# A change to a kernel

A Trainium2 kernel in Tile. Each change is traced through the code before it is run; then its result is given, and at the end why.

## The inputs

From the reference program:

~~~python
D_MODEL = 1024
BATCH = 1
SEQ = 256
DEPTH = 2
BRANCH_W = 512
N_BRANCH = 3
D_FF = 2816
MACARON_W = 0.5
EPS = 1e-6
NEG_INF = -1e30
GM_GROUPS = 4
GM_CH = BRANCH_W // GM_GROUPS
GM_CHUNK = 128
NSA_HEADS = 8
NSA_KV_GROUPS = 2
NSA_HPG = NSA_HEADS // NSA_KV_GROUPS
HEAD_DIM = 64
ROT_DIM = HEAD_DIM // 4
ROPE_THETA = 500000.0
CMP_BLOCK = 32
CMP_STRIDE = 16
CMP_HIDDEN = 2 * HEAD_DIM
SLC_BLOCK = 64
SLC_TOPK = 16
WINDOW = 512
NSA_QCHUNK = 64
FORCE_SCORE = 1e4
CONV_W = 3
A_COLS = 2 * BRANCH_W
Q_COLS = NSA_HEADS * HEAD_DIM
KV_COLS = 6 * NSA_KV_GROUPS * HEAD_DIM
NG_COLS = 3 * NSA_HEADS
C_COLS = 3 * BRANCH_W
IN_COLS = A_COLS + Q_COLS + KV_COLS + NG_COLS + C_COLS
IN_SPLITS = (A_COLS, A_COLS + Q_COLS, A_COLS + Q_COLS + KV_COLS,
             A_COLS + Q_COLS + KV_COLS + NG_COLS)
kernel_name = "hybrid_gmlp_nsa_shortconv_macaron"
_first_inputs = setup_inputs
_narrow_inputs = setup_inputs
~~~

The reference program's inputs, by name, type and shape:

~~~text
x: float32 [1, 256, 1024]
c: float32 [1, 1024]
mod_w: float32 [2, 1024, 9216]
mod_b: float32 [2, 9216]
norm_g: float32 [2, 6, 1024]
ffn_w13: float32 [2, 2, 1024, 5632]
ffn_w2: float32 [2, 2, 2816, 1024]
w_in: float32 [2, 1024, 3864]
gm_ln_g: float32 [2, 512]
gm_ln_b: float32 [2, 512]
gm_ws: float32 [2, 4, 128, 128]
gm_bs: float32 [2, 4, 128]
cmp_pe: float32 [2, 2, 32, 64]
cmp_w1: float32 [2, 2, 2048, 128]
cmp_w2: float32 [2, 2, 128, 64]
conv_w: float32 [2, 3, 512]
w_branch: float32 [2, 3, 512, 1024]
w_gate: float32 [2, 1024, 3072]
w_out: float32 [2, 1024, 1024]
~~~

## The kernel

This version passes the check below. Parts that the changes do not touch are left out, as marked.

~~~python
from collections import deque
from contextlib import ExitStack
import concourse.bass as bass
import concourse.tile as tile
from concourse import mybir
from concourse._compat import with_exitstack
from concourse.masks import make_identity
F32 = mybir.dt.float32
F32R = mybir.dt.float32r
BF16 = mybir.dt.bfloat16
AF = mybir.ActivationFunctionType
ALU = mybir.AluOpType
AX = mybir.AxisListType
PSUM = bass.MemoryType.PSUM
L = 2
S = 256
D = 1024
FF = 2816
P = 128
NT = 2
NCH = FF // 256
EPS = 1e-6
NEG = -1e30
GELU_C = 0.035677408136300125
GELU_K = 22.363860002236387
RAW_BUFS = 3
UNIT_BUFS = 8
HOLD_CH = 4
HOLD_END = 2
OUT_END = 4
OUT_AT = 3
S4 = 14
F1 = 3
F2 = (5, 6)
LAG = 2
PEND_AT = 4
MSTEP0 = (0, 1, 2, 4, 1, 2, 1, 2)
MSTEP = (2, 2, 1, 1, 1, 1, 1, 1, 1)
AFTER = (0, 0, 2, 3, 4, 5, 6, 6)
N0 = 4
S2 = 9
MIX_STEP = (2, 1, 1, 1, 0, 0, 0, 0, 1, 2, 2, 2)
N_PAIRS = L * (2 * 33 + 40 + 36)
def consts():
# ... lines 45 to 47 left out
    inv = (1.0 / (500000.0 ** (np.arange(0, 16, 2, dtype=np.float32) / 16.0))).astype(np.float32)
    ang = (pos[:, None] * inv[None, :]).astype(np.float32)
    cos, sin = np.cos(ang).astype(np.float32), np.sin(ang).astype(np.float32)
    cos16 = np.concatenate([cos, cos], 1).reshape(NT, P, 16).transpose(1, 0, 2)
    sin16 = np.concatenate([sin, sin], 1).reshape(NT, P, 16).transpose(1, 0, 2)
    q = np.arange(P)
    diag = np.where(q[None, :] <= q[:, None], 0.0, NEG).astype(np.float32)
    t = np.arange(S).reshape(NT, P).T
    end = np.arange(15) * 16 + 31
    ok = end[None, None, :] <= t[:, :, None]
    cbias = np.where(ok, 0.0, NEG).astype(np.float32)
    cone = ok.astype(np.float32)
    o["rope"] = np.concatenate([cos16.reshape(P, 32), sin16.reshape(P, 32)], 1)
    own = (np.arange(P)[:, None] // 15 == np.arange(8)[None, :]).astype(np.float32)
    o["mask"] = np.concatenate([diag, cbias.reshape(P, 30), cone.reshape(P, 30), own], 1)
    return o
@with_exitstack
def trunk(ctx: ExitStack, tc: tile.TileContext, order, x_in, c_in, wst, smalls, gmws, ng_rows, modb, lnrows, rope_c, mask_c, out):
    nc = tc.nc
    E = ctx.enter_context
    cp = E(tc.tile_pool(name="cp", bufs=1))
    rawp = E(tc.tile_pool(name="rawp", bufs=RAW_BUFS))
    wp = E(tc.tile_pool(name="wp", bufs=UNIT_BUFS))
    sp = E(tc.tile_pool(name="sp", bufs=1))
    ps_y = E(tc.tile_pool(name="ps_y", bufs=4, space=PSUM))
    ps_m = E(tc.tile_pool(name="ps_m", bufs=2, space=PSUM))
    ps_t = E(tc.tile_pool(name="ps_t", bufs=2, space=PSUM))
    V, A, G, T = nc.vector, nc.scalar, nc.gpsimd, nc.tensor
    def s4(name, shape=(P, NT, 512), dt=F32):
        return sp.tile(list(shape), dt, name=name, tag="s4", bufs=S4)
    def s2(name, shape=(P, NT, 256), dt=F32):
        return sp.tile(list(shape), dt, name=name, tag="s2", bufs=S2)
    def yt_tile(name, shape, dt=F32R):
        return sp.tile(list(shape), dt, name=name, tag="s4", bufs=S4)
    def sm(name, shape, bufs=4):
        return sp.tile(list(shape), F32, name=name, tag=name, bufs=bufs)
    def y_tile(name, n=2):
        return [ps_y.tile([P, 512], F32, name=name, tag="y") for _ in range(n)]
    def m_tile(name):
        return ps_m.tile([P, 512], F32, name=name, tag="m")
    def t_tile(name):
        return ps_t.tile([P, 512], F32, name=name, tag="t")
    sizes = [("cT", 8), ("ngT", L * 3 * 8), ("mbT", L * 6 * 8), ("conv", L * 12), ("pe", L * 32), ("bs", L * 4), ("cw2", L * 256)]
    tot = sum(n for _, n in sizes)
    sml = cp.tile([P, tot], F32, name="sml")
    early = 8 + L * 3 * 8 + L * 6 * 8
    crow1 = s4("crow1", (1, D))
    nc.sync.dma_start(crow1, c_in)
    nc.sync.dma_start(sml[:, :early], smalls[:, :early])
    view, at = {}, 0
    for n, w in sizes:
        view[n] = sml[:, at : at + w]
        at += w
    x_t = [cp.tile([P, D], F32, name=f"x{t}") for t in range(NT)]
    rope = cp.tile([P, 2, NT, 16], F32, name="rope")
    mask = cp.tile([P, 196], F32, name="mask")
    ident = cp.tile([P, P], F32, name="ident")
    make_identity(nc, ident)
    ones_r = cp.tile([P, P], F32R, name="ones_r")
    G.memset(ones_r.bitcast(F32), 1.0)
    mhalf = cp.tile([P, 16], F32, name="mhalf")
    G.memset(mhalf, -0.5)
    kcB = cp.tile([P, 2, 30], F32, name="kcB")
    G.memset(kcB, 0.0)
    cact = cp.tile([P, 8], F32, name="cact")
    cth = cp.tile([P, 8], F32, name="cth")
    A.activation(cth, view["cT"], AF.Tanh, scale=0.5)
    V.scalar_tensor_tensor(out=cact, in0=cth, scalar=1.0, in1=view["cT"], op0=ALU.add, op1=ALU.mult)
    V.tensor_scalar(cact, cact, 0.5, None, op0=ALU.mult)
    crow2 = s4("crow2", (1, D))
    A.activation(crow2, crow1, AF.Tanh, scale=0.5)
    V.scalar_tensor_tensor(out=crow2, in0=crow2, scalar=1.0, in1=crow1, op0=ALU.add, op1=ALU.mult)
    V.tensor_scalar(crow2, crow2, 0.5, None, op0=ALU.mult)
    crow = cp.tile([P, D], F32, name="crow")
    for h in range(2):
        pt = t_tile("crow")
        T.matmul(pt, lhsT=ones_r[0:1].bitcast(F32), rhs=crow2[:, h * 512 : (h + 1) * 512], start=True, stop=True)
        A.activation(crow[:, h * 512 : (h + 1) * 512], pt, AF.Copy)
    def load(desc, cols=2048):
        i = len(order)
        order.append(desc)
        raw = rawp.tile([P, 2048], F32, name="raw", tag="raw")
        nc.sync.dma_start(raw[:, :cols], wst[i, :, :cols])
        return raw
    def units(desc, width=1024):
        raw = load(desc, 2 * width)
        res = []
        for u in range(2):
            hi = wp.tile([P, 1024], F32R, name="hi", tag="hi")
            lo = wp.tile([P, 1024], F32R, name="lo", tag="lo")
            src = raw[:, u * width : (u + 1) * width]
            A.activation(hi[:, :width], src, AF.Copy)
            V.tensor_tensor(lo[:, :width], src, hi[:, :width].bitcast(F32), ALU.subtract)
            res.append((hi, lo))
        return res
    def mm3(o, xh, xl, wh, wl, start, stop):
        T.matmul(o, lhsT=xh, rhs=wh, start=start, stop=False)
        T.matmul(o, lhsT=xh, rhs=wl, start=False, stop=False)
        T.matmul(o, lhsT=xl, rhs=wh, start=False, stop=stop)
    def rows(ap2, n):
        return bass.AP(tensor=ap2.tensor, offset=ap2.offset, ap=[[0, P], [1, n]])
    mods = {}
    def mod_cols(l, i):
        raw_c = cp.tile([P, 8, 2], F32, name="mraw", tag="mraw", bufs=2)
        o = cp.tile([P, 8, 2], F32, name="mcol", tag="mcol", bufs=2)
        mods[(l, i)] = o
        mb = view["mbT"][:, (l * 3 + i) * 16 : (l * 3 + i + 1) * 16].rearrange("p (j k) -> p k j", j=2)
        for k in range(8):
# ... lines 156 to 161 left out
            if k < 7:
                yield
        if not (l == 0 and i == 0):
            V.tensor_tensor(o, raw_c, mb, ALU.add)
            V.scalar_tensor_tensor(out=o[:, :, 1], in0=o[:, :, 1], scalar=1.0, in1=view["ngT"][:, (l * 3 + i) * 8 : (l * 3 + i + 1) * 8], op0=ALU.add, op1=ALU.mult)
        yield
    def mod_gate(l, i):
        acc = s4("acc", (P, D))
        G.memset(acc, 0.0)
        G.dma_start(acc[0:1, :], modb[l, 3 * i + 2])
        for h in range(4):
# ... lines 173 to 176 left out
            if h < 3:
                yield
        o = cp.tile([P, D], F32, name="gate", tag="gate", bufs=1)
        nc.sync.dma_start(o, rows(ng_rows[l, i], D))
        ah, al = s4("ah", (P, D), F32R), s4("al", (P, D), F32R)
        A.activation(ah, acc, AF.Copy)
        V.tensor_tensor(al, acc, ah.bitcast(F32), ALU.subtract)
        yield
        for h in range(2):
            pt = t_tile("modg")
            hs = slice(h * 512, (h + 1) * 512)
            T.matmul(pt, lhsT=ones_r, rhs=ah[:, hs], start=True, stop=False)
            T.matmul(pt, lhsT=ones_r, rhs=al[:, hs], start=False, stop=True)
            V.scalar_tensor_tensor(out=o[:, hs], in0=pt, scalar=1.0 if i == 1 else 0.5, in1=o[:, hs], op0=ALU.mult, op1=ALU.mult)
        mods[(l, i, "g")] = o
        yield
    jobs = deque()
    def mod_step(n=1):
        for _ in range(n):
            while jobs:
                try:
                    next(jobs[0])
                    break
                except StopIteration:
                    jobs.popleft()
    def mod_all():
        while jobs:
            mod_step()
    def rstd(name, ss, n):
        v = sm(name + "v", [P, 2])
        V.tensor_scalar(v[:, 0:1], ss[:, 0:1], 1.0 / n, EPS, op0=ALU.mult, op1=ALU.add)
        V.scalar_tensor_tensor(out=v[:, 1:2], in0=ss[:, 1:2], scalar=1.0 / n, in1=v[:, 0:1], op0=ALU.mult, op1=ALU.add)
        r = sm(name + "r", [P, 1])
        G.tensor_tensor(r, v[:, 1:2], mhalf[:, 0:1], ALU.pow)
        return r
    def square(src, ss):
        j = cp.tile([P, 512], BF16, name="junk", tag="junk", bufs=2)
        A.activation(j, src, AF.Square, accum_out=ss)
    halves = [slice(0, 512), slice(512, 1024)]
    def post(t, y, g):
        ss = sm("ssy", [P, 2])
        u = s4("u", (P, D))
        for i, h in enumerate(halves):
            square(y[i], ss[:, i : i + 1])
            if i == 0:
                V.tensor_tensor(u[:, h], y[i], g[:, h], ALU.mult)
        r = rstd("ry", ss, D)
        V.tensor_tensor(u[:, h], y[i], g[:, h], ALU.mult)
        for h in halves:
            V.scalar_tensor_tensor(out=x_t[t][:, h], in0=u[:, h], scalar=r, in1=x_t[t][:, h], op0=ALU.mult, op1=ALU.add)
    def norm(t):
        ss = sm("ssx", [P, 2])
        for i, h in enumerate(halves):
            square(x_t[t][:, h], ss[:, i : i + 1])
        r = rstd("rx", ss, D)
        xn = s4("xn", (P, D))
        for h in halves:
            V.tensor_scalar(xn[:, h], x_t[t][:, h], r, None, op0=ALU.mult)
        return xn
    def modulate(t, xn, hT, mc):
        h32 = s4("h32", (P, 8, P))
        for hh in range(2):
            pt = t_tile("xT")
            for i in range(4):
                k = 4 * hh + i
# ... lines 242 to 252 left out
    def hT_tiles():
        return [cp.tile([P, 8, S], F32R, name=f"hT{i}", tag=f"hT{i}", bufs=1) for i in range(2)]
    def proj_steps(o, t, hT, us, width, kpu=2):
        n = len(us) * kpu
        for k in range(n):
            hi, lo = us[k // kpu]
            c = (k % kpu) * width
            ts = slice(t * P, (t + 1) * P)
            mm3(o, hT[0][:, k, ts], hT[1][:, k, ts], hi[:, c : c + width], lo[:, c : c + width], k == 0, k == n - 1)
            yield
    def proj(*args):
        for _ in proj_steps(*args):
            pass
# ... lines 266 to 285 left out
    def first_two(ps, us, widths, hT, pend):
        for t in range(NT):
            for i in range(2):
                for k, _ in enumerate(proj_steps(ps(i, t), t, hT, us[i], widths[i])):
                    if t == 0 and i == 1 and k == PEND_AT:
                        pend()
    def ffn(l, f, hT, pend, nxt):
        hid = {}
        def chunk_units(j):
            return units(("w13", l, f, j, 0)) + units(("w13", l, f, j, 1))
        def gate_t(t, pm, st):
            if t == 0:
                st["h"] = s2("ht")
            h = st["h"][:, t]
            A.activation(h, pm[:, :256], AF.Tanh, scale=0.5)
            V.scalar_tensor_tensor(out=h, in0=h, scalar=1.0, in1=pm[:, :256], op0=ALU.add, op1=ALU.mult)
            V.tensor_tensor(h, h, pm[:, 256:], ALU.mult)
        def chunk_end(j):
            pt = t_tile("hT")
            for t in range(NT):
                for k in range(2):
                    T.transpose(out=pt[:, k * S + t * P : k * S + (t + 1) * P], in_=st[j]["h"][:, t, k * P : (k + 1) * P], identity=ident)
            o = s4("hid", (P, 2, 512), F32R)
            A.activation(o[:, 0], pt, AF.Copy, scale=0.5)
            V.scalar_tensor_tensor(out=o[:, 1], in0=pt, scalar=0.5, in1=o[:, 0].bitcast(F32), op0=ALU.mult, op1=ALU.subtract)
            hid[j] = o
        y = [None, None]
        w2 = {}
        def down_t(js, t):
            if js[0] == 0:
                y[t] = y_tile("yf")
            for n, ns in enumerate(halves):
                for j in js:
                    for k in range(2):
                        kt = 2 * j + k
                        hi, lo = w2[j][k]
                        c = slice(k * S + t * P, k * S + (t + 1) * P)
                        mm3(y[t][n], hid[j][:, 0, c], hid[j][:, 1, c], hi[:, ns], lo[:, ns], kt == 0, kt == 2 * NCH - 1)
        def down(j):
            w2[j] = units(("w2", l, f, j))
            for t in range(NT):
                down_t([j], t)
# ... lines 328 to 365 left out
        def ps(i, t):
            if (i, t) == (0, 1):
                gate_t(0, pms[0, 0], st[0])
            if (i, t) == (1, 1):
                gate_t(0, pms[1, 0], st[1])
            pms[i, t] = m_tile("gu")
            return pms[i, t]
# ... lines 373 to 382 left out
        for j in range(n0, NCH):
# ... lines 384 to 394 left out
            if j - 1 < first_held:
                down(j - 1)
            mod_step(MSTEP0[j - n0] if l + f == 0 else MSTEP[j - 2])
        mod_all()
        for j in range(first_held, NCH):
            w2[j] = units(("w2", l, f, j))
        def held(t, part):
            if part == 0:
                down_t([first_held], t)
                if t == 0:
                    chunk_end(NCH - 1)
                for j in range(first_held + 1, NCH - HOLD_END):
                    down_t([j], t)
            else:
                down_t(range(NCH - HOLD_END, NCH), t)
        return finish(held, y, mods[(l, 2 * f, "g")], nxt)
    def transposed(src, name):
        for h in range(2):
            pt = t_tile(name)
            for i in range(2):
                for t in range(NT):
                    T.transpose(out=pt[:, i * S + t * P : i * S + (t + 1) * P], in_=src[:, t, (2 * h + i) * P : (2 * h + i + 1) * P], identity=ident)
            yield h, pt.rearrange("p (a b) -> p a b", a=2)
    def mixing(l, hT, pend, nxt):
        def in_units(lo_c, n):
            return units(("in", l, ((lo_c, n),), 0)) + units(("in", l, ((lo_c, n),), 1))
        def chunk_steps(evac, us, name, width=512, src=None, kpu=2, ts=range(NT)):
            for t, o in zip(ts, y_tile(name, len(ts))):
                yield from proj_steps(o[:, :width], t, src or hT, us, width, kpu)
                evac(t, o)
        def gelu2(o, xx, p):
            A.activation(p, xx, AF.Square)
            V.scalar_tensor_tensor(out=p, in0=p, scalar=GELU_K, in1=xx, op0=ALU.add, op1=ALU.mult)
            A.activation(p, p, AF.Tanh, scale=GELU_C)
            V.scalar_tensor_tensor(out=o, in0=p, scalar=1.0, in1=xx, op0=ALU.add, op1=ALU.mult)
        KV = 1024 + 512
# ... lines 431 to 434 left out
        cB = (kv[1], kv[3], kv[5])
        merged, rest = [None, None], []
        def bulk():
            def run(us, name, evac, hooks, **kw):
                for k, _ in enumerate(chunk_steps(evac, us, name, **kw)):
                    if k in hooks:
                        hooks[k]()
                    yield
            h2 = s4("h2")
            yield from run(in_units(C0 + 512, 512), "cg", lambda t, p: A.activation(h2[:, t], p, AF.Copy), {})
            yield from run(in_units(C0 + 1024, 512), "xt", lambda t, p: V.tensor_tensor(h2[:, t], h2[:, t], p, ALU.mult), {})
            mod_step(MIX_STEP[4])
            h2T, cv = s4("h2T", (P, 4, S)), s4("cv", (P, 4, S))
            def conv():
                for h, pt in transposed(h2, "h2t"):
                    A.activation(h2T[:, 2 * h : 2 * h + 2], pt, AF.Copy)
                for k in range(4):
                    w = [view["conv"][:, (l * 4 + k) * 3 + i : (l * 4 + k) * 3 + i + 1] for i in range(3)]
                    V.tensor_scalar(cv[:, k], h2T[:, k], w[2], None, op0=ALU.mult)
                    V.scalar_tensor_tensor(out=cv[:, k, 1:], in0=h2T[:, k, : S - 1], scalar=w[1], in1=cv[:, k, 1:], op0=ALU.mult, op1=ALU.add)
                    V.scalar_tensor_tensor(out=cv[:, k, 2:], in0=h2T[:, k, : S - 2], scalar=w[0], in1=cv[:, k, 2:], op0=ALU.mult, op1=ALU.add)
            bg = s4("bg")
            yield from run(in_units(C0, 512), "bg", lambda t, p: A.activation(bg[:, t], p, AF.Copy), {6: conv})
            yT[2] = [s4("yTc", (P, 4, S), F32R) for _ in range(2)]
            def gated():
                for h, pt in transposed(bg, "bgt"):
                    hs = slice(2 * h, 2 * h + 2)
                    V.tensor_tensor(cv[:, hs], cv[:, hs], pt, ALU.mult)
                    A.activation(yT[2][0][:, hs], cv[:, hs], AF.Copy)
                    V.tensor_tensor(yT[2][1][:, hs], cv[:, hs], yT[2][0][:, hs].bitcast(F32), ALU.subtract)
            mod_step(MIX_STEP[5])
            ws = s2("ws", (P, 4, P))
            nc.sync.dma_start(ws, gmws[l])
            G.affine_select(out=ws, in_=ws, pattern=[[0, 4], [1, P]], compare_op=ALU.is_ge, fill=0.0, base=0, channel_multiplier=-1)
            wsh, wsl = s2("wsh", (P, 4, P), F32R), s2("wsl", (P, 4, P), F32R)
            A.activation(wsh, ws, AF.Copy)
            V.tensor_tensor(wsl, ws, wsh.bitcast(F32), ALU.subtract)
            ln = s4("ln", (P, 2, 512))
            nc.sync.dma_start(ln.rearrange("p a b -> p (a b)"), rows(lnrows[l], 1024))
            v2, vh, vl = s4("v2"), s4("vh", dt=F32R), s4("vl", dt=F32R)
            def normed(t, p):
                o = v2[:, t]
                gelu2(o, p, o)
                st, mv = sm("bst", [P, 6], bufs=2), sm("mv", [P, 2], bufs=2)
                V.bn_stats(out=st, in_=o)
                V.bn_aggr(out=mv, in_=st)
                vr = sm("lnr", [P, 1], bufs=2)
                V.tensor_scalar(vr, mv[:, 1:2], 0.25, EPS, op0=ALU.mult, op1=ALU.add)
                G.tensor_tensor(vr, vr, mhalf[:, 0:1], ALU.pow)
                V.tensor_scalar(vr, vr, 0.5, None, op0=ALU.mult)
                V.tensor_scalar(o, o, mv[:, 0:1], vr, op0=ALU.subtract, op1=ALU.mult)
                V.tensor_tensor(o, o, ln[:, 0], ALU.mult)
                V.tensor_tensor(o, o, ln[:, 1], ALU.add)
                A.activation(vh[:, t], o, AF.Copy)
                V.tensor_tensor(vl[:, t], o, vh[:, t].bitcast(F32), ALU.subtract)
            yield from run(in_units(512, 512), "v", normed, {6: gated})
            mod_step(MIX_STEP[6])
            u2, gp = s4("u2"), s4("gp")
            yield from run(in_units(0, 512), "u", lambda t, p: gelu2(u2[:, t], p, gp[:, t]), {})
            mod_step(MIX_STEP[7])
            ya = s4("ya")
            yT[0] = [s4("yTa", (P, 4, S), F32R) for _ in range(2)]
            def spatial():
                sv = [p.rearrange("p (b n c) -> p b n c", b=2, n=2)[:, i] for p in y_tile("sv") for i in range(2)]
                for g in range(4):
                    gs = slice(g * P, (g + 1) * P)
                    mm3(sv[g], wsh[:, g], wsl[:, g], vh[:, :, gs], vl[:, :, gs], True, True)
                for g in range(4):
                    gs = slice(g * P, (g + 1) * P)
                    V.scalar_tensor_tensor(out=ya[:, :, gs], in0=sv[g], scalar=view["bs"][:, l * 4 + g : l * 4 + g + 1], in1=u2[:, :, gs], op0=ALU.add, op1=ALU.mult)
            def spatial_t():
                for h, pt in transposed(ya, "yat"):
                    hs = slice(2 * h, 2 * h + 2)
                    A.activation(yT[0][0][:, hs], pt, AF.Copy, scale=0.5)
                    V.scalar_tensor_tensor(out=yT[0][1][:, hs], in0=pt, scalar=0.5, in1=yT[0][0][:, hs].bitcast(F32), op0=ALU.mult, op1=ALU.subtract)
            def gate(b, n, hooks):
                th = s4("th")
                us = units(("gate", l, b, n, 0)) + units(("gate", l, b, n, 1))
                yield from run(us, "gt", lambda t, p: A.activation(th[:, t], p, AF.Tanh, scale=0.5), hooks)
                return th
            def branch(b, n, th, first, hooks, ts=range(NT)):
                if first:
                    merged[n] = th
                def add(t, p):
                    V.scalar_tensor_tensor(out=th[:, t], in0=th[:, t], scalar=1.0, in1=p, op0=ALU.add, op1=ALU.mult)
                    if not first:
                        V.tensor_tensor(merged[n][:, t], merged[n][:, t], th[:, t], ALU.add)
                us = units(("br", l, b, n))
                yield from run(us, "br", add, hooks, src=yT[b], ts=ts)
                if len(ts) < NT:
                    rest.append(chunk_steps(add, us, "br", src=yT[b], ts=(1,)))
            th = yield from gate(2, 0, {10: spatial})
            yield from branch(2, 0, th, True, {4: spatial_t})
            mod_step(MIX_STEP[8])
            for i, (b, n) in enumerate(((2, 1), (0, 0), (0, 1))):
                th = yield from gate(b, n, {})
                yield from branch(b, n, th, b == 2, {})
                mod_step(MIX_STEP[9 + i])
            ths = []
            for n in range(2):
                th = yield from gate(1, n, {})
                ths.append(th)
            mod_all()
            yield "b"
            yield from branch(1, 0, ths[0], False, {})
            yield from branch(1, 1, ths[1], False, {1: lambda: merged_t(0, 0), 3: lambda: merged_t(0, 1)}, (0,))
        fg = bulk()
        at_b = []
        def fill(n):
            for _ in range(n):
                if at_b:
                    return
                if next(fg) == "b":
                    at_b.append(1)
        uA = units(("in", l, cA, 0), 816) + units(("in", l, cA, 1), 816)
        uq = in_units(1024, 512)
        p_a, p_q = y_tile("kva"), y_tile("q")
        first_two(lambda i, t: (p_a, p_q)[i][t][:, : (408, 512)[i]], (uA, uq), (408, 512), hT, pend)
        mod_step(MIX_STEP[0])
        def twice(o, src, n):
            A.activation(o, src.rearrange("p (b d) -> p b d", d=64).unsqueeze(2).to_broadcast([P, n, 2, 64]), AF.Copy)
        krot = s4("krot", (P, NT, 4, 2, 64))
        kvc = s4("kvc", (P, NT, 4, 2, 64))
        sg = sm("sg", [P, NT, 8, 3], bufs=1)
        for t in range(NT):
            twice(krot[:, t], p_a[t][:, 0:256], 4)
            twice(kvc[:, t, 0:2], p_a[t][:, 256:384], 2)
            A.activation(sg[:, t].rearrange("p h b -> p (h b)"), p_a[t][:, 384:408], AF.Tanh, scale=0.5)
        V.tensor_scalar(sg, sg, 0.5, 0.5, op0=ALU.mult, op1=ALU.add)
        qraw = s4("qraw", (P, NT, 8, 64))
        for t in range(NT):
            A.activation(qraw[:, t].rearrange("p h d -> p (h d)"), p_q[t], AF.Copy)
        uB = units(("in", l, cB, 0), 768) + units(("in", l, cB, 1), 768)
        qT = s4("qT", (P, 4, S))
        kTh, kTl = s4("kTh", (P, 4, S), F32R), s4("kTl", (P, 4, S), F32R)
        kc2 = s4("kc2", (P, 4, S))
        G.memset(kTl[64:128].bitcast(F32), 0.0)
        def query_t():
            for h, pt in transposed(qraw.rearrange("p t h d -> p t (h d)"), "qt"):
                A.activation(qT[:, 2 * h : 2 * h + 2], pt, AF.Copy)
        def rotate(buf):
            mc, ms = s2("mc", (P, NT, 8, 16)), s2("ms", (P, NT, 8, 16))
            cs = [rope[:, i].unsqueeze(2).to_broadcast([P, NT, 8, 16]) for i in range(2)]
            V.tensor_tensor(mc, buf[:, :, :, 0:16], cs[0], ALU.mult)
            V.tensor_tensor(ms, buf[:, :, :, 0:16], cs[1], ALU.mult)
            V.tensor_tensor(buf[:, :, :, 0:8], mc[:, :, :, 0:8], ms[:, :, :, 8:16], ALU.subtract)
            V.tensor_tensor(buf[:, :, :, 8:16], mc[:, :, :, 8:16], ms[:, :, :, 0:8], ALU.add)
        def key_t(src, h):
            pt = t_tile("kt")
            p3 = pt.rearrange("p (a b) -> p a b", a=2)
            for i in range(2):
                for t in range(NT):
                    T.transpose(out=p3[:, i, t * P : (t + 1) * P], in_=src[:, t, 2 * h + i].rearrange("p a d -> p (a d)"), identity=ident)
            hs = slice(2 * h, 2 * h + 2)
            if src is krot:
                A.activation(kTh[:, hs], p3, AF.Copy)
                V.tensor_tensor(kTl[0:64, hs], p3[0:64], kTh[0:64, hs].bitcast(F32), ALU.subtract)
            else:
                A.activation(kc2[0:64, hs], p3[0:64], AF.Copy)
                A.activation(kc2[64:128, hs, 0 : S - 1], p3[64:128, :, 1:S], AF.Copy)
        def split_q(t):
            qhl = s4("qhl", (P, 8, 2, 64), F32R)
            A.activation(qhl[:, :, 0], qraw[:, t], AF.Copy)
            V.tensor_tensor(qhl[:, :, 1], qraw[:, t], qhl[:, :, 0].bitcast(F32), ALU.subtract)
            return qhl
        def query_hl(qhl):
            o = s4("qhT", (P, 8, P), F32R)
            for h in range(2):
                pt = t_tile("qht")
                for i in range(4):
                    T.transpose(out=pt[:, i * P : (i + 1) * P], in_=qhl[:, 4 * h + i].rearrange("p a d -> p (a d)").bitcast(F32), identity=ident)
                A.activation(o[:, 4 * h : 4 * h + 4].rearrange("p h q -> p (h q)"), pt, AF.Copy)
            return o
        vd = s4("vd", (P, NT, 4, 2, 64), F32R)
        def keys(t, p):
            twice(kvc[:, t, 2:4], p[:, 0:128], 2)
            pv = p[:, 128:384].rearrange("p (n d) -> p n d", n=4)
            A.activation(vd[:, t, :, 0], pv, AF.Copy)
            V.tensor_tensor(vd[:, t, :, 1], pv, vd[:, t, :, 0].bitcast(F32), ALU.subtract)
        rotate(krot.rearrange("p t h i d -> p t (h i) d"))
        for k, _ in enumerate(chunk_steps(keys, uB, "kvb", 384)):
            if k == 3:
                query_t()
                rotate(qraw)
                mod_step(MIX_STEP[1])
            if k == 6:
                key_t(kvc, 0)
            if k == 9:
                key_t(krot, 0)
                mod_step(MIX_STEP[2])
            if k == 12:
                key_t(krot, 1)
        mod_step(MIX_STEP[3])
        qhl = split_q(0)
        w1s = [load(("cw1", l, kind)) for kind in range(2)]
        fill(F1)
        key_t(kvc, 1)
        qhT = [query_hl(qhl), None]
        vc = sp.tile([120, 2, 64], F32R, name="vc", tag="vc", bufs=1)
        hid = []
        for kind in range(2):
            w1 = w1s[kind]
            blk = s2("blk", (P, 16, 2, 15))
            src = kc2[:, 2 * kind]
            src = bass.AP(tensor=src.tensor, offset=src.offset, ap=[src.ap[0], [2, 16], [S, 2], [16, 15]])
            pe = view["pe"][:, (l * 2 + kind) * 16 : (l * 2 + kind + 1) * 16]
            pe = pe.unsqueeze(2).unsqueeze(3).to_broadcast([P, 16, 2, 15])
            V.tensor_tensor(blk, src, pe, ALU.add)
            if kind == 1:
                fill(F1)
            ph = m_tile("ph")
            for k in range(16):
                T.matmul(ph[:30, :P], lhsT=blk[:, k].rearrange("p g n -> p (g n)"), rhs=w1[:, k * P : (k + 1) * P], start=k == 0, stop=k == 15)
            gg, g2 = sm("cgp", [30, P], bufs=1), sm("cg2", [30, P], bufs=2)
            gelu2(g2, ph[:30, :P], gg)
            hid.append(g2)
        qhl = split_q(1)
        fill(F1)
        h30 = []
        for g2 in hid:
            pg = t_tile("pg")
            T.transpose(out=pg[:, :30], in_=g2, identity=ident[:30, :30])
            x = sm("h30", [P, 30], bufs=2)
            A.activation(x, pg[:, :30], AF.Copy)
            h30.append(x)
        fill(F1)
        w2 = [view["cw2"][:, (l * 2 + kind) * P : (l * 2 + kind + 1) * P] for kind in range(2)]
        po = t_tile("po")
        T.matmul(po[:, :30], lhsT=w2[0], rhs=h30[0], start=True, stop=True)
        for i in range(2):
            rs = slice(64 * i, 64 * i + 64)
            A.activation(kcB[rs, :, 15 * i : 15 * i + 15], po[rs, :30].rearrange("p (g n) -> p g n", g=2), AF.Copy, scale=0.5)
        h120 = s2("h120", (P, 2, 4, 15))
        A.activation(h120, h30[1].rearrange("p (g n) -> p g n", g=2).unsqueeze(2).to_broadcast([P, 2, 4, 15]), AF.Copy)
        po = t_tile("po")
        T.matmul(po[0:120, :64], lhsT=h120.rearrange("p g h n -> p (g h n)"), rhs=w2[1][:, :64], start=True, stop=True)
        A.activation(vc[:, 0], po[0:120, :64], AF.Copy, scale=0.5)
        V.scalar_tensor_tensor(out=vc[:, 1], in0=po[0:120, :64], scalar=0.5, in1=vc[:, 0].bitcast(F32), op0=ALU.mult, op1=ALU.subtract)
        fill(F1)
        pcv = m_tile("pc")[:, :240].rearrange("p (t h n) -> p t h n", t=NT, h=8)
        for t in range(NT):
            for hp in range(4):
                T.matmul(pcv[:, t, 2 * hp : 2 * hp + 2].rearrange("p h n -> p (h n)"), lhsT=qT[:, hp, t * P : (t + 1) * P], rhs=kcB[:, hp // 2], start=True, stop=True)
        pc = sm("pcs", [P, NT, 8, 15], bufs=1)
        cbias = mask[:, 128:158].rearrange("p (t n) -> p t n", t=NT)
        cone = mask[:, 158:188].rearrange("p (t n) -> p t n", t=NT)
        for t in range(NT):
            V.scalar_tensor_tensor(out=pc[:, t], in0=pcv[:, t], scalar=0.125, in1=cbias[:, t : t + 1].to_broadcast([P, 8, 15]), op0=ALU.mult, op1=ALU.add)
        cmx = sm("cmx", [P, NT, 8], bufs=1)
        V.tensor_reduce(cmx, pc, axis=AX.X, op=ALU.max)
        V.tensor_tensor(pc, pc, cmx.unsqueeze(3).to_broadcast([P, NT, 8, 15]), ALU.subtract)
        A.activation(pc, pc, AF.Exp)
        csum = sm("csum", [P, NT, 8], bufs=1)
        V.tensor_reduce(csum, pc, axis=AX.X, op=ALU.add)
        V.tensor_tensor(pc, pc, cone.unsqueeze(2).to_broadcast([P, NT, 8, 15]), ALU.mult)
# ... lines 690 to 692 left out
        yT[1] = [s4("yTb", (P, 4, S), F32R) for _ in range(2)]
        khv = kTh.rearrange("p (b g) n -> p b g n", b=2)
        klv = kTl.rearrange("p (b g) n -> p b g n", b=2)
        pcs, pTs, prs = {}, {}, {}
        def scores(t, h):
            g, nk = h // 4, (t + 1) * P
            sc = m_tile("sc")[:, : 2 * nk].rearrange("p (b n) -> p b n", b=2)
            T.matmul(sc, lhsT=qhT[t][:, h], rhs=khv[:, :, g, :nk], start=True, stop=False)
            T.matmul(sc, lhsT=qhT[t][:, h], rhs=klv[:, :, g, :nk], start=False, stop=True)
            dg = sc[:, :, t * P : nk]
            V.tensor_tensor(dg, dg, mask[:, 0:128].unsqueeze(1).to_broadcast([P, 2, P]), ALU.add)
            mx, nsum = sm("mx", [P, 2]), sm("nsum", [P, 2])
            V.tensor_reduce(mx, sc, axis=AX.X, op=ALU.max)
            V.tensor_scalar(mx, mx, -0.125, None, op0=ALU.mult)
            pr = s2("pr", (P, 2, nk))
            for br in range(2):
                A.activation(pr[:, br], sc[:, br], AF.Exp, scale=0.125, bias=mx[:, br : br + 1], accum_out=nsum[:, br : br + 1])
            V.reciprocal(nsum, nsum)
            V.tensor_tensor(nsum, nsum, sg[:, t, h, 1:3], ALU.mult)
            V.tensor_scalar(pr[:, 0], pr[:, 0], nsum[:, 0:1], None, op0=ALU.mult)
            A.activation(pr[:, 1], pr[:, 1], AF.Copy, scale=nsum[:, 1:2])
            prs[t, h] = pr
        def weights_t(t, h):
            nk = (t + 1) * P
            if h % 2 == 0:
                pTs[t, h // 2] = [s4("pT", (P, 2 * (t + 1), 2, P), F32R) for _ in range(2)]
            pT = pTs[t, h // 2]
            tp = t_tile("pt")
            prf = prs.pop((t, h)).rearrange("p b n -> p (b n)")
            for n in range(2 * (t + 1)):
                T.transpose(out=tp[:, n * P : (n + 1) * P], in_=prf[:, n * P : (n + 1) * P], identity=ident)
            src = tp[:, : 2 * nk].rearrange("p (n q) -> p n q", q=P)
            A.activation(pT[0][:, :, h % 2], src, AF.Copy)
            V.tensor_tensor(pT[1][:, :, h % 2], src, pT[0][:, :, h % 2].bitcast(F32), ALU.subtract)
        def cmp_t(t):
            tp = t_tile("pct")[0:120, :P]
            T.transpose(out=tp, in_=pc[:, t].rearrange("p h n -> p (h n)"), identity=ident)
            w = s2("cw", (P, 2, P), F32R)[0:120]
            A.activation(w[:, 0], tp, AF.Copy)
            V.tensor_tensor(w[:, 1], tp, w[:, 0].bitcast(F32), ALU.subtract)
            own = mask[0:120, 188:196].unsqueeze(2).to_broadcast([120, 8, P])
            o = [s4("pcw", (P, 8, P), F32R)[0:120] for _ in range(2)]
            for i, x in enumerate(o):
                V.tensor_tensor(x, w[:, i].bitcast(F32).unsqueeze(1).to_broadcast([120, 8, P]), own, ALU.mult)
            pcs[t] = o
        def values(t, hp):
            g, nb = hp // 2, t + 1
            po = m_tile("pv")[:, :256]
            hs = slice(2 * hp, 2 * hp + 2)
            pT = pTs.pop((t, hp))
            pairs = [(vc, [x[:, hs].rearrange("p h q -> p (h q)") for x in pcs[t]])]
            for n in range(2 * nb):
                br, kt = n // nb, n % nb
                pairs.append((vd[:, kt, 2 * br + g], [x[:, n].rearrange("p h q -> p (h q)") for x in pT]))
            for n, (v, (ph, pl)) in enumerate(pairs):
                if n > 0:
                    T.matmul(po[0:64], lhsT=v[:, 0], rhs=pl, start=False, stop=False)
                T.matmul(po, lhsT=v.rearrange("p a d -> p (a d)"), rhs=ph, start=n == 0, stop=n == 2 * nb)
                if n == 0:
                    T.matmul(po[0:64], lhsT=v[:, 0], rhs=pl, start=False, stop=False)
            ts = slice(t * P, (t + 1) * P)
            hi, lo = [x[:, hp, ts] for x in yT[1]]
            od = sm("od", [P, P], bufs=2)
            A.activation(hi[0:64], po[0:64, 0:P], AF.Copy)
            A.activation(od[64:128], po[0:64, P:256], AF.Copy)
            A.activation(od[0:64], po[64:128, 0:P], AF.Copy)
            A.activation(hi[64:128], od[64:128], AF.Copy)
            V.tensor_tensor(lo[0:64], po[0:64, 0:P], hi[0:64].bitcast(F32), ALU.subtract)
            V.tensor_tensor(lo[64:128], od[64:128], hi[64:128].bitcast(F32), ALU.subtract)
            V.tensor_tensor(lo[0:64], lo[0:64].bitcast(F32), od[0:64], ALU.add)
            V.tensor_tensor(lo[64:128], lo[64:128].bitcast(F32), po[64:128, P:256], ALU.add)
        heads = [(t, h) for t in range(NT) for h in range(8)]
        for i in range(len(heads) + 4):
            if i < len(heads):
                t, h = heads[i]
                scores(t, h)
                fill(F2[t])
                if h == 0:
                    cmp_t(t)
                if (t, h) == (0, 4):
                    qhT[1] = query_hl(qhl)
            if 0 <= i - LAG < len(heads):
                weights_t(*heads[i - LAG])
                fill(F2[heads[i - LAG][0]])
            j = i - LAG - 1
            if 0 <= j < len(heads) and heads[j][1] % 2 == 1:
                values(heads[j][0], heads[j][1] // 2)
        fill(1000)
        mT = [[yt_tile("mT", [P, 4, S]) for _ in range(2)] for _ in range(2)]
        def merged_t(n, t):
            pt = t_tile("mt")
            for i in range(4):
                T.transpose(out=pt[:, i * P : (i + 1) * P], in_=merged[n][:, t, i * P : (i + 1) * P], identity=ident)
            pv = pt.rearrange("p (a b) -> p a b", a=4)
            hi, lo = [x[:, :, t * P : (t + 1) * P] for x in mT[n]]
            A.activation(hi, pv, AF.Copy, scale=0.5)
            V.scalar_tensor_tensor(out=lo, in0=pv, scalar=0.5, in1=hi.bitcast(F32), op0=ALU.mult, op1=ALU.subtract)
        for _ in fg:
            pass
        wo = []
        for h in range(4):
            wo += units(("out", l, h))
        y = [y_tile("yo"), None]
        def out_steps(t, ks):
            ts = slice(t * P, (t + 1) * P)
            for n, ns in enumerate(halves):
                for k in ks:
                    hi, lo = mT[k // 4]
                    mm3(y[t][n], hi[:, k % 4, ts], lo[:, k % 4, ts], wo[k][0][:, ns], wo[k][1][:, ns], k == 0, k == 7)
        def down(t, part):
# ... lines 803 to 807 left out
            elif part == 0:
# ... lines 809 to 814 left out
                out_steps(1, range(4, OUT_END))
            else:
                out_steps(1, range(OUT_END, 8))
        return finish(down, y, mods[(l, 1, "g")], nxt)
    for t in range(NT):
        nc.sync.dma_start(x_t[t], x_in[0, t * P : (t + 1) * P, :])
    jobs.append(mod_cols(0, 0))
    hT, pend = hT_tiles(), None
    for l in range(L):
        if l > 0:
# ... lines 825 to 831 left out
        hT, pend = mixing(l, hT, pend, (l, 2))
        jobs.append(mod_gate(l, 2))
        if l + 1 < L:
            jobs.append(mod_cols(l + 1, 0))
        hT, pend = ffn(l, 1, hT, pend, (l + 1, 0) if l + 1 < L else None)
def pack(inp, order):
    import numpy as np
    st = np.zeros((N_PAIRS, P, 2048), np.float32)
    def put(i, blocks):
        at = 0
        for b in blocks:
            st[i, :, at : at + b.shape[1]] = b
            at += b.shape[1]
    def kt(w, k):
        return w[k * P : (k + 1) * P]
    for i, d in enumerate(order):
        kind, l = d[0], d[1]
        if kind == "w13":
            w, j = inp["ffn_w13"][l, d[2]], d[3]
            cols = [(256 * j, 256), (FF + 256 * j, 256)]
            put(i, [kt(w, k)[:, c : c + n] for k in range(4 * d[4], 4 * d[4] + 4) for c, n in cols])
        elif kind == "w2":
            put(i, [kt(inp["ffn_w2"][l, d[2]], 2 * d[3] + k) for k in range(2)])
        elif kind == "in":
            w = inp["w_in"][l]
            put(i, [kt(w, k)[:, c : c + n] for k in range(4 * d[3], 4 * d[3] + 4) for c, n in d[2]])
        elif kind == "gate":
            w, c = inp["w_gate"][l], D * d[2] + 512 * d[3]
            put(i, [kt(w, k)[:, c : c + 512] for k in range(4 * d[4], 4 * d[4] + 4)])
        elif kind == "br":
            put(i, [kt(inp["w_branch"][l, d[2]], k)[:, 512 * d[3] : 512 * d[3] + 512] for k in range(4)])
        elif kind == "out":
            put(i, [kt(inp["w_out"][l], 2 * d[2] + k) for k in range(2)])
        elif kind == "cw1":
            put(i, [kt(inp["cmp_w1"][l, d[2]], k) for k in range(16)])
        elif kind == "mod":
            put(i, [kt(inp["mod_w"][l], 2 * d[3] + k)[:, D * d[2] : D * d[2] + D] for k in range(2)])
        else:
            w = inp["mod_w"][l]
            put(i, [w[:, D * (3 * d[2] + j) + P * d[3] : D * (3 * d[2] + j) + P * d[3] + P].T for j in range(2)])
    return st
def kernel(**inputs):
    import numpy as np
    import concourse.bacc as _bacc
    from concourse.bass_utils import run_bass_kernel_spmd as _run
    inp = {k: np.ascontiguousarray(v) for k, v in inputs.items()}
    arrays = {"x_dram": inp["x"], "c_dram": inp["c"]}
# ... lines 879 to 897 left out
    aps = {k: nc.dram_tensor(k, a.shape, F32, kind="ExternalInput").ap() for k, a in arrays.items()}
    wst = nc.dram_tensor("w_dram", (N_PAIRS, P, 2048), F32, kind="ExternalInput").ap()
    out = nc.dram_tensor("out_0_dram", (1, S, D), F32, kind="ExternalOutput").ap()
# ... lines 901 to 908 left out
~~~

## The check

Each version is built for the chip and then run in the instruction-level simulator with its race detector on. The run must end, and the outputs must be finite and agree with the reference within bounds. A version can fail by a data race, a semaphore race, a deadlock, NaN or inf, wrong values, a read of memory that it has not written, or a refusal by the build. The simulator fills memory that was never written with NaN and refuses most reads of bytes that still belong to an earlier tile. Tile gives a tile its slot at its first write; tiles of one tag take their slots in the order in which the code first writes them, while other ready work may be reordered; a deadlock over slots is found when the kernel is built.

## Change 1, to the kernel above

~~~diff
--- before.py
+++ after.py
@@ -109,6 +109,8 @@
     G.memset(mhalf, -0.5)
     kcB = cp.tile([P, 2, 30], F32, name="kcB")
     G.memset(kcB, 0.0)
+    cg = cp.tile([96, P], F32, name="cg")
+    G.memset(cg, 0.0)
     cact = cp.tile([P, 8], F32, name="cact")
     cth = cp.tile([P, 8], F32, name="cth")
     A.activation(cth, view["cT"], AF.Tanh, scale=0.5)
@@ -523,11 +525,11 @@
                 yield from run(us, "br", add, hooks, src=yT[b], ts=ts)
                 if len(ts) < NT:
                     rest.append(chunk_steps(add, us, "br", src=yT[b], ts=(1,)))
-            th = yield from gate(2, 0, {10: spatial})
-            yield from branch(2, 0, th, True, {4: spatial_t})
+            th = yield from gate(2, 0, {})
+            yield from branch(2, 0, th, True, {4: spatial})
             mod_step(MIX_STEP[8])
             for i, (b, n) in enumerate(((2, 1), (0, 0), (0, 1))):
-                th = yield from gate(b, n, {})
+                th = yield from gate(b, n, {8: spatial_t} if i == 0 else {})
                 yield from branch(b, n, th, b == 2, {})
                 mod_step(MIX_STEP[9 + i])
             ths = []
@@ -568,7 +570,6 @@
         qT = s4("qT", (P, 4, S))
         kTh, kTl = s4("kTh", (P, 4, S), F32R), s4("kTl", (P, 4, S), F32R)
         kc2 = s4("kc2", (P, 4, S))
-        G.memset(kTl[64:128].bitcast(F32), 0.0)
         def query_t():
             for h, pt in transposed(qraw.rearrange("p t h d -> p t (h d)"), "qt"):
                 A.activation(qT[:, 2 * h : 2 * h + 2], pt, AF.Copy)
@@ -588,22 +589,21 @@
             hs = slice(2 * h, 2 * h + 2)
             if src is krot:
                 A.activation(kTh[:, hs], p3, AF.Copy)
-                V.tensor_tensor(kTl[0:64, hs], p3[0:64], kTh[0:64, hs].bitcast(F32), ALU.subtract)
+                V.tensor_tensor(kTl[:, hs], p3, kTh[:, hs].bitcast(F32), ALU.subtract)
             else:
                 A.activation(kc2[0:64, hs], p3[0:64], AF.Copy)
                 A.activation(kc2[64:128, hs, 0 : S - 1], p3[64:128, :, 1:S], AF.Copy)
-        def split_q(t):
-            qhl = s4("qhl", (P, 8, 2, 64), F32R)
-            A.activation(qhl[:, :, 0], qraw[:, t], AF.Copy)
-            V.tensor_tensor(qhl[:, :, 1], qraw[:, t], qhl[:, :, 0].bitcast(F32), ALU.subtract)
-            return qhl
-        def query_hl(qhl):
+        def query_hl(t):
             o = s4("qhT", (P, 8, P), F32R)
-            for h in range(2):
-                pt = t_tile("qht")
-                for i in range(4):
-                    T.transpose(out=pt[:, i * P : (i + 1) * P], in_=qhl[:, 4 * h + i].rearrange("p a d -> p (a d)").bitcast(F32), identity=ident)
-                A.activation(o[:, 4 * h : 4 * h + 4].rearrange("p h q -> p (h q)"), pt, AF.Copy)
+            pt = t_tile("qht")
+            for i in range(4):
+                T.transpose(out=pt[:, i * P : (i + 1) * P], in_=qraw[:, t, 2 * i : 2 * i + 2].rearrange("p a d -> p (a d)"), identity=ident)
+            pv = pt.rearrange("p (a q) -> p a q", a=4)
+            ov = o.rearrange("p (a i) q -> p a i q", i=2)
+            for i in range(2):
+                r, s = slice(64 * i, 64 * i + 64), slice(64 - 64 * i, 128 - 64 * i)
+                A.activation(ov[r, :, i], pv[r], AF.Copy)
+                V.tensor_tensor(ov[s, :, i], pv[r], ov[r, :, i].bitcast(F32), ALU.subtract)
             return o
         vd = s4("vd", (P, NT, 4, 2, 64), F32R)
         def keys(t, p):
@@ -625,38 +625,38 @@
             if k == 12:
                 key_t(krot, 1)
         mod_step(MIX_STEP[3])
-        qhl = split_q(0)
         w1s = [load(("cw1", l, kind)) for kind in range(2)]
         fill(F1)
         key_t(kvc, 1)
-        qhT = [query_hl(qhl), None]
+        qhT = [query_hl(0), None]
         vc = sp.tile([120, 2, 64], F32R, name="vc", tag="vc", bufs=1)
-        hid = []
+        blks = []
         for kind in range(2):
-            w1 = w1s[kind]
-            blk = s2("blk", (P, 16, 2, 15))
+            blk = s2("blk", (P, 16, 32))
+            G.memset(blk[:, :, 30:32], 0.0)
             src = kc2[:, 2 * kind]
             src = bass.AP(tensor=src.tensor, offset=src.offset, ap=[src.ap[0], [2, 16], [S, 2], [16, 15]])
             pe = view["pe"][:, (l * 2 + kind) * 16 : (l * 2 + kind + 1) * 16]
             pe = pe.unsqueeze(2).unsqueeze(3).to_broadcast([P, 16, 2, 15])
-            V.tensor_tensor(blk, src, pe, ALU.add)
-            if kind == 1:
-                fill(F1)
-            ph = m_tile("ph")
-            for k in range(16):
-                T.matmul(ph[:30, :P], lhsT=blk[:, k].rearrange("p g n -> p (g n)"), rhs=w1[:, k * P : (k + 1) * P], start=k == 0, stop=k == 15)
-            gg, g2 = sm("cgp", [30, P], bufs=1), sm("cg2", [30, P], bufs=2)
-            gelu2(g2, ph[:30, :P], gg)
-            hid.append(g2)
-        qhl = split_q(1)
+            V.tensor_tensor(blk[:, :, 0:30].rearrange("p k (g n) -> p k g n", g=2), src, pe, ALU.add)
+            blks.append(blk)
+            fill(F1)
+        ph = m_tile("ph")
+        for k in range(0, 16, 2):
+            for j in range(4):
+                c = k + j % 2
+                T.matmul(ph[32 * j : 32 * j + 32, :P], lhsT=blks[j // 2][:, c], rhs=w1s[j // 2][:, c * P : (c + 1) * P], start=k == 0, stop=k == 14, tile_position=(0, 32 * j), skip_group_check=True)
+        odd = sm("cgp", [96, P], bufs=1)
+        for r in (0, 64):
+            A.activation(odd[r : r + 32], ph[r + 32 : r + 64, :P], AF.Copy)
+            V.tensor_tensor(cg[r : r + 32], ph[r : r + 32, :P], odd[r : r + 32], ALU.add)
+        gelu2(cg, cg, odd)
         fill(F1)
-        h30 = []
-        for g2 in hid:
-            pg = t_tile("pg")
-            T.transpose(out=pg[:, :30], in_=g2, identity=ident[:30, :30])
-            x = sm("h30", [P, 30], bufs=2)
-            A.activation(x, pg[:, :30], AF.Copy)
-            h30.append(x)
+        pg = t_tile("pg")
+        T.transpose(out=pg[:, :96], in_=cg, identity=ident[:96, :96])
+        h96 = sm("h30", [P, 96], bufs=1)
+        A.activation(h96, pg[:, :96], AF.Copy)
+        h30 = [h96[:, 0:30], h96[:, 64:94]]
         fill(F1)
         w2 = [view["cw2"][:, (l * 2 + kind) * P : (l * 2 + kind + 1) * P] for kind in range(2)]
         po = t_tile("po")
@@ -770,7 +770,7 @@
                 if h == 0:
                     cmp_t(t)
                 if (t, h) == (0, 4):
-                    qhT[1] = query_hl(qhl)
+                    qhT[1] = query_hl(1)
             if 0 <= i - LAG < len(heads):
                 weights_t(*heads[i - LAG])
                 fill(F2[heads[i - LAG][0]])
~~~

### Trace

1. Hunks in order.
- H1: new `cg` [96,128] F32 in `cp`, zeroed once by GpSimd.
- H2: `spatial` moves to step 4 of `branch(2,0)`, `spatial_t` to step 8 of `gate(2,1)`; tags y, t, s4.
- H3: the memset of `kTl[64:128]` goes.
- H4: `kTl` is written on all partitions; `split_q` goes; `query_hl(t)` transposes `qraw` and splits hi/lo from `pt`; tags s4, t.
- H5: `blk` becomes (P,16,32) with a pad memset; both kinds share one m tile `ph` in four column tiles; new `odd` (tag cgp), `h96` (tag h30); one F1 fill pattern changes.
- H6: `query_hl(1)`.

2. H3/H4, `kTl`. Is the upper half written before `scores`? `key_t(krot,0)` at k=9 and `key_t(krot,1)` at k=12 write `kTl[:, 0:2]` and `[:, 2:4]` on 128 partitions; `kvb` yields 16 times, so both fire. `twice` duplicates each key, so both halves hold k: `kTh`=[kh;kh], `kTl`=[kl;kl]. A query column [qh;ql] gives qh·kh+ql·kh+qh·kl+ql·kl, the full product, one small term more than before. The removed memset was the first write of `kTl`; the slot is now taken later, which shortens its life.

3. `query_hl` values. Transpose i takes heads 2i, 2i+1: `pv[0:64,a]` is head 2a, `pv[64:128,a]` head 2a+1. `ov[:, a, i]` is `o[:, 2a+i]`.
- i=0: r=0:64, s=64:128. hi into `o[0:64, even]`, lo into `o[64:128, even]`.
- i=1: r=64:128, s=0:64. hi into `o[64:128, odd]`, lo into `o[0:64, odd]`.
All of `o` is written. Odd heads are [ql;qh], harmless because `kTh` and `kTl` now have equal halves; with the old zero half qh·kl would have been lost. The subtract has one PSUM and one SBUF input on the same r, output shifted by 64 over 64 partitions, starting at a quadrant. `rotate(qraw)` at k=3 precedes both calls, as it preceded `split_q`.

4. s4 pressure. `qraw` now lives to head (0,4); `qhl(1)` lived exactly there before, and two `qhl` tiles vanish, so that peak does not rise. `ya` is first written 10 steps later, `yT[0]` 12 steps later; `u2`, `vh`, `vl` live 10 steps longer, with no new s4 tile from `bulk` in that span.

5. H2 hooks. Does each fire? `gate` has 4 units × kpu 2 = 8 steps per t, 16 in all; `branch` has 2 units, 4 per t, 8 in all. Hook 4 of the branch is the first step of t=1; hook 8 of `gate(2,1)` likewise. `spatial` writes `ya` before `spatial_t` reads it, and `yT[0]` is first read in `branch(0,0)` at i=1, after `gate(2,1)` at i=0.

6. y slots (4) at `spatial`. br0 is evacuated by `add(0)`, issued before step 4; br1 is open; the gt tiles were evacuated earlier. sv0 and sv1 make at most br0, br1, sv0, sv1 = 4. Each sv tile holds two groups in one bank, but `mm3(..., True, True)` closes g=0 before g=1 starts, so cleared bits harm nothing. `wsh`, `wsl` hold two s2 slots 10 steps longer, about one head of the attention loop; alongside them stand up to three or four `pr` and `cw`, below 9.

7. `blk`. 16×32×4 = 2048 B per partition, equal to the s2 size 2×256×4. The memset covers columns 30:32, the add 0:30, so `blks[.][:, c]` [128,32] is fully written. Largest `src` index: 30+16·14 = 254 inside a row of 256, and the upper half of `kc2` is written for 0:255. Index map unchanged.

8. raw slots (3). `w1s` holds two until the matmuls. Before, `w1s[0]` was released after one fill and `w1s[1]` after two; now both stay through three fills of 3 steps. The fills run `cg`: `in_units` loads two raws at step 0; the next `in_units` comes after 16 steps, and only 9 have run. The two loads share the third slot in turn, each released by its `units` copies, which do not depend on `ph`. `mod_step(MIX_STEP[4])` comes after 32 steps and has count 0. No cycle here.

9. The packed matmuls. k=0: j=0 kind 0 c=0 into 0:32; j=1 kind 0 c=1 into 32:64; j=2 kind 1 c=0 into 64:96; j=3 kind 1 c=1 into 96:128. k=14: c=14, 15, with stop. Even chunks sum in quadrants 0 and 2, odd in 1 and 3; all 16 chunks are covered per kind. Four groups are open in one bank: does a later start clear an earlier group? The Trainium skill, "PSUM — Partial Sum Buffer", states that the start flag clears the bank only on the quadrants the matmul writes, and that groups in different quadrants are independent. M=32 is exactly one quadrant each. All four use row tile 0, so the warning on different row tiles in one bank does not apply. The Trainium skill, "TensorE: Matmul & The Clock Gate", requires the column position to equal the output's start partition, at 0/32/64/96: `tile_position=(0, 32 * j)` matches `ph[32 * j : ...]`. Pad rows 30, 31 come out as zero.

10. Combining. r=0: `odd[0:32]` = `ph[32:64]`, `cg[0:32]` = `ph[0:32]`+`odd[0:32]`. r=64: `odd[64:96]` = `ph[96:128]`, `cg[64:96]` = `ph[64:96]`+`odd[64:96]`. One PSUM input each. `odd[32:64]` is unwritten: is it read? `gelu2(cg, cg, odd)` begins with `A.activation(p, xx, AF.Square)`, writing all 96 partitions of `odd` from `cg` before any read of `p`. `cg[32:64]` is zero from H1; gelu gives (tanh 0 + 1)·0 = 0, so it stays zero for layer 1. The final op writes `cg` in place, elementwise, both inputs starting at partition 0.

11. Transpose. `cg` [96,128] with `ident[:96,:96]` gives `pg[:, :96]`, fully copied to `h96`. Kind 0 is columns 0:30, kind 1 columns 64:94, matching `h30`; ordering (g n) is unchanged, so `po` and `h120` read the same values.

12. Space. `cg` adds 512 B; cgp stays 512 B; `cg2` (2×512 B) goes; h30 goes from 2×~128 B to 384 B. Net is a slight decrease.

13. Fills. Six F1 fills before and six now (one, two in the loop, two, then the one after `vc`); before: one, one, two, one = five. Correction: five before, six... recount now: after `w1s`, two in the loop, after `gelu2`, after `h96`, after `vc` = six, against five. Three more bulk steps precede attention, so hooks shift earlier relative to heads; `fill` stops at "b" either way. `finish` and the mod bodies are left out and are not judged.

14. Weighing. No certain fault was found. The riskiest new access is the four concurrent groups in `ph`, closed by `ph[32 * j : 32 * j + 32, :P]` with `start=k == 0`; next is `odd[32:64]`, closed by the Square. A slot deadlock on s4 from the shifted interleave remains possible but is not shown. A pass is expected.

Verdict before the run: it passes the check (chance of passing: 77 in 100).

### Result

The version deadlocked.

~~~text
DeadlockException: Deadlock detected!
Tile gate_4493 (needed by I-4494, InstDMACopy from kernel.py::182) is waiting for a slot of tag 'gate' (without tag= or offset=, a tile's tag is its name) of pool 'cp' (bufs=1); all of that tag's slots are held by gate_2002.
Tile pct_2901 (needed by I-2902, InstMatmult from kernel.py::729) is waiting for a slot of tag 't' of pool 'ps_t' (bufs=2); all of that tag's slots are held by pt_2751, pt_2847.
Tile pT_2750 (needed by I-2755, InstTensorTensor from kernel.py::726) is waiting for a slot of tag 's4' of pool 'sp' (bufs=14); all of that tag's slots are held by kTh_1917, kTl_1918, pT_2749, pcw_2288, pcw_2289, qhT_2543, u2_2679, vd_1920, vh_2504, vl_2505, yTb_2251, yTb_2252, yTc_2492, yTc_2493.
Tile sv_2983 (needed by I-2985, InstMatmult from kernel.py::146) is waiting for a slot of tag 'y' of pool 'ps_y' (bufs=4); all of that tag's slots are held by br_2934, br_2935, gt_2836, gt_2837.
Tile sc_3063 (needed by I-3064, InstMatmult from kernel.py::700) is waiting for a slot of tag 'm' of pool 'ps_m' (bufs=2); all of that tag's slots are held by pv_2945, sc_2961.
Tile hi_3230 (needed by I-3232, InstActivation from kernel.py::141) is waiting for a slot of tag 'hi' (without tag= or offset=, a tile's tag is its name) of pool 'wp' (bufs=8); all of that tag's slots are held by hi_3020, hi_3024, hi_3030, hi_3034, hi_3135, hi_3139, hi_3220, hi_3224.
Tile raw_3415 (needed by I-3416, InstDMACopy from kernel.py::132) is waiting for a slot of tag 'raw' (without tag= or offset=, a tile's tag is its name) of pool 'rawp' (bufs=3); all of that tag's slots are held by raw_3228, raw_3314, raw_3405.
If the tiles on a line above must be live at the same time, raise bufs= for their tag or give some of them another tag.
  line 902, in kernel: with tile.TileContext(nc) as tc:
~~~

## Trying a fix

The message shows a ring. `pT_2750` needs one of 14 s4 slots; `u2_2679`, `vh_2504` and `vl_2505` hold three until `spatial` runs. Its `sv_2983` needs a y slot, but `gt_2836`, `gt_2837`, `br_2934` and `br_2935` hold all four. The gt tiles are emptied into `th`, an s4 tile first written after `pT_2750`. Moving `spatial` to step 4 of `branch(2, 0)` put the br pair ahead of the sv pair. Step 6 counted the gt tiles as evacuated without the slot that `th` needs. At step 10 of the gate, two gt and two sv tiles fill the four y slots; the products can then read `vh` and `vl` and free two slots before `th` is written. Dropping the extra fill alone would leave `ya` behind later pT tiles, so `spatial` goes back.

~~~diff
--- before.py
+++ after.py
@@ -526,6 +526,6 @@
                 if len(ts) < NT:
                     rest.append(chunk_steps(add, us, "br", src=yT[b], ts=(1,)))
-            th = yield from gate(2, 0, {})
-            yield from branch(2, 0, th, True, {4: spatial})
+            th = yield from gate(2, 0, {10: spatial})
+            yield from branch(2, 0, th, True, {})
             mod_step(MIX_STEP[8])
             for i, (b, n) in enumerate(((2, 1), (0, 0), (0, 1))):
~~~

Freeing `vh` and `vl` leaves room for both pT tiles, then `th` and `ya`. `ya` still precedes the second `pcw` pair, since that fill covers bulk steps 88 to 93 and `spatial` is at 90. The late `spatial_t` keeps `ya` in s4; the next pT pair then relies on branch(2, 1) finishing with yTc in the free y slots. That count is exactly 14, so a second slot deadlock is the main risk, beside untested values in the packed matmuls. Chance of passing: 77 in 100.

The patched version passed the check.

The pass bears out that `spatial` behind the br pair closed the ring; the patched version was not run on a chip. The sentence on room in the forecast was too generous: the slots of `vh` and `vl` cover `pT_2750` and `th`, and `ya` needs one more, which comes when `values(0, 2)` has read the `pT` pair. The patch cures the fault for the check. It gives up one part of the change, the later `spatial`, and keeps the later `spatial_t`. The forecast's count of 14 and the claim about dropping a fill alone are readings of the code that no run tested separately.

## Why change 1 failed

The deciding rule is the check's: a tile gets its slot at its first write, in code order within a tag. Work that writes no new tile of that tag can still go ahead of the waiting write.

The original line `gate(2, 0, {10: spatial})` was protected by this. Its `mm3` calls write only `y` slots and read tiles already written, so they could free `s4` slots while `th` still waited for one.

On a chip. The build stops while the instructions are being ordered, so no program exists and nothing reaches a chip.

The trace in hindsight. Step 6 closed the `y` count with "the gt tiles were evacuated earlier". That took code order as completion. The evacuation `A.activation(th[:, t], p, AF.Tanh, scale=0.5)` is the first write of `th = s4("th")`, and `add` needs `th` too. The worst case ahead of `sv` was gt, gt, br, br.

Step 4 saw that `u2`, `vh` and `vl` "live 10 steps longer" but looked only at new tiles "from `bulk`". It never listed the live `s4` tiles against `S4 = 14`. Six fills of 3 steps, then 5 per call, place `weights_t(0, 4)` after 73 bulk steps. By then `kTh`, `kTl`, `vd`, the second `qhT`, `u2`, `vh`, `vl` and two each of `pcw`, `yTb`, `yTc` hold 13 slots, and the `pT` pair needs two.

Step 14 named an `s4` deadlock as possible and dropped it uncounted. No second fault showed: the patched version passed with the packed matmuls and the new `query_hl` in place.

To carry over. When a hook that frees tiles is moved later in interleaved Tile code, list the live tiles of the tag at its tightest first write. Then check that the freeing instruction can get its own PSUM slot without any evacuation that needs a later slot of that same tag.
